# A change to a kernel

A Trainium2 kernel in raw Bass. Each change is traced through the code before it is run; then its result is given, and at the end why.

## The inputs

From the reference program:

~~~python
D_MODEL = 1024
BATCH = 1
SEQ = 256
DEPTH = 2
GRID_W = 64
CTX_LEN = 256
N_MIXERS = 3
NORM_EPS = 1e-6
CHUNK = 64
GLA_HEADS = 4
GLA_KEY = D_MODEL // 2
GLA_VAL = D_MODEL
GLA_DK = GLA_KEY // GLA_HEADS
GLA_DV = GLA_VAL // GLA_HEADS
GLA_RANK = 16
GLA_GATE_NORM = 16.0
GLA_IN = 2 * GLA_KEY + 2 * GLA_VAL + 2 * GLA_RANK
RW_HEAD = 64
RW_HEADS = D_MODEL // RW_HEAD
RW_DECAY_LORA = 64
RW_A_LORA = 64
RW_G_LORA = 160
RW_GN_EPS = 64e-5
MB_INNER = 2 * D_MODEL
MB_HEADDIM = 64
MB_HEADS = MB_INNER // MB_HEADDIM
MB_GROUPS = 4
MB_HPG = MB_HEADS // MB_GROUPS
MB_STATE = 128
MB_BC = MB_GROUPS * MB_STATE
MB_CONV_W = 5
MB_CONV_CH = MB_INNER + 2 * MB_BC
MB_IN = 2 * MB_INNER + 2 * MB_BC + 2 * MB_HEADS
D_FF = 2816
N_EXPERTS = 8
TOP_K = 2
D_FF_EXPERT = 3584
N_GLA = len(range(0, DEPTH, N_MIXERS))
N_RWKV = len(range(1, DEPTH, N_MIXERS))
N_MAMBA = len(range(2, DEPTH, N_MIXERS))
N_DENSE = len(range(0, DEPTH, 2))
N_MOE = len(range(1, DEPTH, 2))
~~~

The reference program's inputs, by name, type and shape:

~~~text
x: float32 [1, 256, 1024]
c: float32 [1, 1024]
ctx: float32 [1, 256, 1024]
c_ctx: float32 [1024]
mod_w: float32 [2, 1024, 6144]
mod_b: float32 [2, 6144]
norm_g: float32 [2, 4, 1024]
gla_w_in: float32 [1, 1024, 3104]
gla_w_g2: float32 [1, 2, 16, 512]
gla_b_g: float32 [1, 2, 512]
gla_norm_g: float32 [1, 256]
gla_w_out: float32 [1, 1024, 1024]
rw_mu: float32 [1, 6, 1024]
rw_w_rkv: float32 [1, 3, 1024, 1024]
rw_w_o: float32 [1, 1024, 1024]
rw_w0: float32 [1, 2, 1024]
rw_w1: float32 [1, 2, 1024, 64]
rw_w2: float32 [1, 2, 64, 1024]
rw_a0: float32 [1, 2, 1024]
rw_a1: float32 [1, 2, 1024, 64]
rw_a2: float32 [1, 2, 64, 1024]
rw_g1: float32 [1, 1024, 160]
rw_g2: float32 [1, 160, 1024]
rw_k_k: float32 [1, 1024]
rw_k_a: float32 [1, 1024]
rw_r_k: float32 [1, 16, 64]
rw_ln_g: float32 [1, 1024]
rw_ln_b: float32 [1, 1024]
mb_w_in: float32 [0, 1024, 5184]
mb_conv_w: float32 [0, 5, 3072]
mb_conv_b: float32 [0, 3072]
mb_dt_bias: float32 [0, 2, 32]
mb_a_log: float32 [0, 2, 32]
mb_d: float32 [0, 32]
mb_norm_g: float32 [0, 2048]
mb_w_out: float32 [0, 2048, 1024]
ff_w_gu: float32 [1, 1024, 5632]
ff_w_d: float32 [1, 2816, 1024]
moe_router: float32 [1, 1024, 8]
moe_w_gu: float32 [1, 8, 1024, 7168]
moe_w_d: float32 [1, 8, 3584, 1024]
~~~

## The kernel

This version passes the check below. Parts that the changes do not touch are left out, as marked.

~~~python
import concourse.bass as bass
from concourse import mybir
from contextlib import ExitStack
import numpy as np
F32 = mybir.dt.float32
ALU = mybir.AluOpType
ACT = mybir.ActivationFunctionType
AX = mybir.AxisListType
P = 128
D = 1024
KT = D // P
SEG = 256
TOK = 2 * SEG
CH = 64
NCH = TOK // CH
EPS = 1e-6
GH, GDK, GDV, GRANK = 4, 128, 256, 16
# ... lines 18 to 20 left out
RING = 6
SLOT = 2048
# ... lines 23 to 25 left out
VEC = {}
# ... lines 27 to 31 left out
HP = D // P
SC = SEG // CH
GW = 64
GRK = 160
# ... lines 36 to 43 stand in the diff
        def sb(name, cols):
            return ctx.enter_context(nc.sbuf_tensor(name, [P, cols], F32))
# ... lines 46 to 52 stand in the diff
        gain = sb("gain", 2 * 4 * 16)
        csil = sb("csil", 16)
        ident = sb("ident", P)
        ones = sb("ones", P)
        chunk_reset = sb("chunk_reset", TOK)
        masks2 = sb("masks2", 2 * P)
        mask_fwd, mask_bwd = masks2[:, 0:P], masks2[:, P:2 * P]
        sq = sb("sq", 2 * TOK)
# ... lines 61 to 68 stand in the diff
            n = 1
            for d in dims:
                n *= d
            assert off + n <= ARENA, (off, n)
            v = arena[:, off:off + n]
            if len(dims) == 2:
                return v.rearrange("p (a b) -> p a b", a=dims[0])
            if len(dims) == 3:
                return v.rearrange("p (a b c) -> p a b c", a=dims[0], b=dims[1])
            return v
# ... lines 79 to 86 left out
        R = at(12288, KT, TOK)
# ... lines 88 to 133 left out
        for d in range(2):
# ... lines 135 to 140 left out
            last = halves(own[12]) if d == 0 else [v[:, :].rearrange("p (a b) -> p a b", a=HP) for v in (std, rstd)]
# ... lines 142 to 144 left out
            WORK[d]["e3"] = X[:, :, CH * (2 + d):CH * (2 + d) + CH]
            WORK[d]["t"], WORK[d]["kka"] = halves(own[7])
            WORK[d]["V"] = WORK[d]["T"]
            WORK[d]["ST"] = X[:, :, CH * d:CH * d + CH]
# ... lines 149 to 176 stand in the diff
            "sq_ready sq_used std_ready nt_ready h_ready post_done "
            "pj pj_out gla_prep_v gla_prep_s kd_t kd_t_out "
            "att att_out att_m sup snew sinter y_out fn_sq fn_ss fn_std fn_done "
# ... lines 180 to 186 stand in the diff
            return mods[:, c:c + 1]
        def pre_gain(layer, sub, k, sg):
            c = (layer * 4 + 2 * sub) * 16 + 2 * k + (1 - sg)
            return gain[:, c:c + 1]
        def post_gain(layer, sub, k, sg):
            c = (layer * 4 + 2 * sub + 1) * 16 + 2 * k + (1 - sg)
# ... lines 193 to 204 stand in the diff
            return bank[:, 0:SEG].rearrange("p (c t) -> p c t", c=SC)
        def tok_cols(sg):
            return slice(SEG * sg, SEG * sg + SEG)
        pe_s = [sem(f"scan_pe{d}") for d in range(2)]
        dv_s = [sem(f"scan_dve{d}") for d in range(2)]
        ac_s = [sem(f"scan_act{d}") for d in range(2)]
# ... lines 211 to 216 stand in the diff
            return [v[:, :, i * 256:i * 256 + width] for i in range(n)]
        chunks, frees, first = [], [], {}
        def stream(name, views, said, start, step):
            first[name] = len(chunks)
# ... lines 221 to 242 left out
        KEY_PJ = [p + 34 for p in PJ1]
        MIX_DONE = [PJ1[sg] + n for sg, ns in enumerate(((1, 18, 42, 50), (1, 18, 42, 50, 58, 60))) for n in ns]
        for sg in range(2):
# ... lines 246 to 252 stand in the diff
            PE_STEPS.append(["NT"] + ["Mrb"] * lat + ["Lak"] + ["Mrk"] * lat + ["Vt", "Bt", "T0", "Kt"]
                            + [x for l in levels for x in [f"X{l}"] + [f"TT{l - 1}"] * (l > 1) + [f"TX{l}"]]
                            + ["W", "TT5", "SA"] + ["y"] * lat + ["U"])
# ... lines 256 to 271 left out
        def slot(cid, k):
            v = ring[:, (cid % RING) * SLOT:(cid % RING + 1) * SLOT]
            return v.rearrange("p (k n) -> p k n", k=k)
        def arrived(eng, cid):
            eng.wait_ge(w_in[cid % RING], 16 * (cid // RING + 1))
        block = ctx.enter_context(nc.Block())
        @block.sync
        def _(sp):
# ... lines 280 to 282 left out
            for n, pack in enumerate(PACKS):
                row = 0
                for name, rows in pack:
# ... lines 286 to 290 left out
                    sp.dma_start(packs[row:row + rows, n, :], v.rearrange("(r c) -> r c", c=P)).then_inc(S["vec_in"], 16)
                    row += rows
            for cid, src in enumerate(chunks):
                if cid >= RING:
                    sp.wait_ge(*frees[cid - RING])
                for lat, name in enumerate(("rw_k1", "rw_o")):
                    if cid == first[name]:
                        for d in range(2):
                            sp.wait_ge(dv_s[d], DVS.before(lat, SC))
                kk, cc = src.shape[1], src.shape[2]
                dst = ring[:, (cid % RING) * SLOT:(cid % RING) * SLOT + kk * cc].rearrange("p (k n) -> p k n", k=kk)
                sp.dma_start(dst, src).then_inc(w_in[cid % RING], 16)
                if cid == RING - 1:
                    sp.wait_ge(S["vec_out"], 3)
                    sp.wait_ge(S["x_t_out"], KT)
                    sp.wait_ge(S["zeroed"], 1)
                    for d in range(2):
# ... lines 308 to 330 stand in the diff
        @block.gpsimd
        def _(pool):
            g = nc.gpsimd
            n = [0]
            def link(ins):
                n[0] += 1
                ins.then_inc(S["p_chain"], 1)
                pool.wait_ge(S["p_chain"], n[0])
            link(g.memset(ident[:, :], 0.0))
            g.affine_select(out=ident[:, :], in_=ident[:, :], compare_op=ALU.not_equal, fill=1.0, base=0,
                            pattern=[[-1, P]], channel_multiplier=1).then_inc(S["consts"], 1)
            g.memset(ones[:, :], 1.0).then_inc(S["consts"], 1)
            link(g.memset(chunk_reset[:, :], 1.0))
            g.memset(chunk_reset[:, ::CH], 0.0).then_inc(S["consts"], 1)
# ... lines 345 to 348 left out
            g.affine_select(out=mask_fwd[:, :], in_=mask_fwd[:, :], compare_op=ALU.is_ge, fill=0.0, base=0,
                            pattern=[[1, P]], channel_multiplier=-1).then_inc(S["consts"], 1)
            g.affine_select(out=mask_bwd[:, :], in_=mask_bwd[:, :], compare_op=ALU.is_ge, fill=0.0, base=0,
                            pattern=[[-1, P]], channel_multiplier=1).then_inc(S["consts"], 1)
            pool.wait_ge(S["consts"], 5)
            link(g.memset(mask_fwd[0:CH, CH:P], 0.0))
            g.memset(mask_bwd[CH:P, 0:CH], 0.0).then_inc(S["consts"], 1)
# ... lines 356 to 359 left out
            for q in range(2):
                rows = slice(CH * q, CH * q + CH)
                def select(v, op, base, mult, pattern):
                    g.affine_select(out=v[rows], in_=v[rows], compare_op=op, fill=0.0, base=base,
                                    pattern=pattern, channel_multiplier=mult).then_inc(S["masks1"], 1)
# ... lines 365 to 387 left out
            for sg in range(2):
# ... lines 389 to 392 left out
                for dst, src in ([(LW1[:, :, CH * d:CH * d + CH], A["rw_w1"][0, d].rearrange("(k p) n -> p k n", p=P)) for d in range(2)]
# ... lines 394 to 397 left out
                    pool.dma_start(dst, src).then_inc(S["rw_small"], 16)
# ... lines 399 to 408 left out
            pool.dma_start(GW2B[0:GRK - P, :], A["rw_g2"][0, P:GRK, :]).then_inc(S["rw_small"], 16)
            pool.wait_ge(S["post_done"], 3 * KT)
            pool.dma_start(RT[:, :, :], A["moe_router"][0].rearrange("(k p) n -> p k n", p=P)).then_inc(S["rt_in"], 16)
# ... lines 412 to 422 stand in the diff
            def norm_stats(n, width):
                for k in range(KT):
# ... lines 425 to 427 left out
            pe.wait_ge(S["consts"], 6)
            pe.wait_ge(S["vec_in"], 16 * sum(len(p) for p in PACKS))
            for n, pack in enumerate(PACKS):
                rows = sum(r for _, r in pack)
                T.transpose(ps[6][:, n * P:n * P + rows], packs[0:rows, n, :], ident[0:rows, 0:rows]).then_inc(S["vec_t"], 1)
# ... lines 433 to 439 left out
            def modulation():
                bank = ps[6]
# ... lines 442 to 608 left out
            def segment(sg):
# ... lines 610 to 626 left out
                if sg:
                    project(first["rw_r1"], mix(sg), SEG, 4)
                    src = mix(sg)
# ... lines 630 to 633 left out
            def scan(lat, i):
                bank = [ps[4 * d:4 * d + 4] for d in range(2)]
# ... lines 636 to 707 left out
            for p in range(HP):
# ... lines 709 to 711 left out
                T.matmul(by_chunk(ps[p % 2]), HEAD_ONES[:, :], U1[:, :, p, :], start=True, stop=True).then_inc(S["b_mm"], 1)
# ... lines 713 to 717 left out
            for p in range(HP):
# ... lines 719 to 723 left out
                if p >= 2:
                    pe.wait_ge(S["o_in"], p - 1)
# ... lines 726 to 728 left out
            pe.wait_ge(S["o_in"], HP)
            for i in range(4):
                arrived(pe, first["rw_o"] + i)
                w = slot(first["rw_o"] + i, KT)
                for j in range(2):
                    b = next_bank()
                    for k in range(KT):
# ... lines 736 to 746 stand in the diff
                        ins = T.transpose(ps[2 * t + q][:, (k % 4) * P:(k % 4) * P + P], H3[:, k, t * P:t * P + P], ident[:, :])
                    ins.then_inc(S["h_tm"], 1)
            pe.wait_ge(S["rt_in"], 16)
# ... lines 750 to 753 left out
            ins.then_inc(S["logits"], 1)
            pe.wait_ge(S["sel"], 1)
            T.matmul(ps[5][:, 0:NE], BEFORE[:, :], SEL[:, 0, :], start=True, stop=True)
            T.matmul(ps[5][:, NE:2 * NE], ones[:, :], SEL[:, 0, :], start=True, stop=False)
            T.matmul(ps[5][:, NE:2 * NE], BEFORE[:, :], SEL[:, 1, :], start=False, stop=True)
            for t in range(2):
                ins = T.matmul(ps[5][:, 2 * NE:3 * NE], ones[:, :], SEL[:, t, :], start=(t == 0), stop=(t == 1))
# ... lines 761 to 829 stand in the diff
                for q in range(2):
                    for k in range(4 * q, 4 * q + 4):
                        ins = T.transpose(ps[2 * t + q][:, (k % 4) * P:(k % 4) * P + P],
                                          X[:, k, SEG + t * P:SEG + t * P + P], ident[:, :])
                    ins.then_inc(S["out_t"], 1)
        @block.scalar
        def _(act):
            C = nc.scalar
            n_link = [0]
            def link(ins):
                n_link[0] += 1
                ins.then_inc(S["s_chain"], 1)
                act.wait_ge(S["s_chain"], n_link[0])
            def norm_stats(n, src, width):
                for k in range(KT):
                    if KT * n + k >= 2:
                        act.wait_ge(S["sq_used"], KT * n + k - 1)
                    C.activation(sq[:, (k % 2) * TOK:(k % 2) * TOK + width], src[:, k, :], ACT.Square).then_inc(S["sq_ready"], 1)
                act.wait_ge(S["sq_used"], KT * n + KT)
                C.activation(std[:, 0:width], ps[7][:, 0:width], ACT.Sqrt, scale=1.0 / D, bias=EPS).then_inc(S["std_ready"], 1)
# ... lines 850 to 857 left out
            for k in range(KT):
                act.wait_ge(S["x_t"], k + 1)
                C.copy(X[:, k, :], ps[k % 6][:, :]).then_inc(S["x_t_out"], 1)
            act.wait_ge(S["vec_out"], 3)
            for n, name in enumerate(("c", "c_ctx")):
                C.activation(csil[:, n::2], vecs[:, VEC[name]:VEC[name] + KT], ACT.Silu).then_inc(S["csil"], 1)
# ... lines 864 to 868 left out
            def empty(dst, func=ACT.Copy, rows=P, width=TOK, **kw):
# ... lines 870 to 872 left out
                src = ps[n % 6][0:rows, 0:width]
                if len(dst.shape) == 3:
                    src = src.rearrange("p (c t) -> p c t", c=SC)
                C.activation(dst, src, func, **kw).then_inc(S["pj_out"], 1)
# ... lines 877 to 881 left out
            def prep(d, between):
# ... lines 883 to 885 left out
                for h in range(GH):
                    col = VEC["gla_b_g"] + GH * d + h
# ... lines 888 to 892 left out
                C.activation(E[:, :, :], E[:, :, :], ACT.Ln, bias=1.0).then_inc(S["gla_prep_s"], 1)
                between(1)
                act.wait_ge(S["gla_prep_v"], 5 * d + 1)
                C.activation(E[:, :, :], LA[:, :, :], ACT.Exp, scale=1.0 / 16).then_inc(S["gla_prep_s"], 1)
                between(2)
                act.wait_ge(S["gla_prep_v"], 5 * d + 2)
                C.activation(E[:, :, :], LA[:, :, :], ACT.Exp, scale=-1.0 / 16).then_inc(S["gla_prep_s"], 1)
                between(3)
                act.wait_ge(S["gla_prep_v"], 5 * d + 4)
                C.activation(E[:, :, :], LA[:, :, :], ACT.Exp, scale=-1.0 / 16).then_inc(S["gla_prep_s"], 1)
# ... lines 903 to 910 left out
            for h in range(GH):
                act.wait_ge(S["sinter"], 2 * (NCH - 1) * (h + 1))
                for vt in range(2):
                    C.copy(Y1[:, 2 * h + vt, :], ps[2 + vt][:, :]).then_inc(S["y_out"], 1)
            act.wait_ge(S["y_out"], 2 * GH)
            for h in range(GH):
                for vt in range(2):
                    if h >= 1:
                        act.wait_ge(S["fn_ss"], 2 * h)
                    C.activation(sq[:, vt * TOK:vt * TOK + TOK], Y1[:, 2 * h + vt, :], ACT.Square).then_inc(S["fn_sq"], 1)
# ... lines 921 to 923 left out
                C.activation(std[:, :], ps[h % 2][:, :], ACT.Sqrt, scale=1.0 / GDV, bias=EPS).then_inc(S["fn_std"], 1)
# ... lines 925 to 931 left out
            for p in range(FT // 2):
                for j in range(2):
# ... lines 934 to 937 left out
                    C.activation(SIL[:, n % 4, :], ps[4 * (p % 2) + j][:, :], ACT.Silu).then_inc(S["ff_sil"], 1)
            act.wait_ge(S["ffd"], FT // 2)
            for k in range(KT):
                C.copy(O2[:, k, :], ps[k][:, :]).then_inc(S["ffd_out"], 1)
# ... lines 942 to 945 left out
            def norm_root(sg, p):
                act.wait_ge(S["kn_max"], HP * sg + p + 1)
                q = slice((p % 2) * TOK, (p % 2) * TOK + SEG)
                C.activation(ntmp[:, q], ntmp[:, q], ACT.Sqrt).then_inc(S["kn_sqrt"], 1)
            def segment(sg):
# ... lines 951 to 953 left out
                for hid, func, base, dst in ((WL, ACT.Tanh, "rw_w0", SG), (AL, ACT.Copy, "rw_a0", AA)):
                    empty(hid[:, :], func, width=SEG)
                    for d in range(2):
                        for p in range(HP):
                            col = VEC[base] + HP * d + p
                            empty(pairs(dst[d], p), ACT.Sigmoid, width=SEG, bias=vecs[:, col:col + 1])
                for p in range(HP):
# ... lines 961 to 964 left out
                    col = VEC["rw_k_k"] + p
                    C.activation(sq[:, (p % 2) * TOK:(p % 2) * TOK + SEG], ps[n % 6][:, 0:SEG], ACT.Square,
                                 scale=vecs[:, col:col + 1]).then_inc(S["k_sq"], 1)
# ... lines 968 to 981 left out
            def before_scan(g):
                for d in range(2):
                    w = WORK[d]
                    act.wait_ge(pre_v[d], 3 * g + 2)
                    C.activation(w["e1"], w["e1"], ACT.Exp, scale=-DECAY).then_inc(pre_s[d], 1)
                    C.activation(w["e3"], w["sum"], ACT.Exp, scale=DECAY).then_inc(pre_s[d], 1)
                    act.wait_ge(pre_s[d], 3 * g + 2)
                    C.activation(w["e2"], w["sum"], ACT.Exp, scale=-DECAY).then_inc(pre_s[d], 1)
            def scan(lat, i):
                def step(d, dst, src, func, scale, need):
                    for c, n in need:
                        act.wait_ge(c.sems[d], c.value(lat, i, n))
                    C.activation(dst, src, func, scale=scale).then_inc(ac_s[d], 1)
# ... lines 995 to 1041 left out
            for p in range(HP):
# ... lines 1043 to 1045 left out
                C.activation(sq[:, (p % 2) * TOK:(p % 2) * TOK + SEG], pairs(YY, p), ACT.Square).then_inc(S["var_sq"], 1)
# ... lines 1047 to 1049 left out
                C.activation(std[:, 0:SEG], ps[4 + p % 2][:, 0:SEG], ACT.Sqrt, scale=1.0 / CH, bias=64e-5).then_inc(S["var_std"], 1)
# ... lines 1051 to 1055 left out
            norm_stats(7, X[:, :, tok_cols(1)], SEG)
            modulate(4, H3, 1, 1, (1,))
            for n in range(4):
                act.wait_ge(S["h_tm"], n + 1)
                C.copy(HTM[:, n // 2, 512 * (n % 2):512 * (n % 2) + 512], ps[n][:, :]).then_inc(S["h_tm_out"], 1)
            act.wait_ge(S["ex_in"], 1)
# ... lines 1062 to 1088 stand in the diff
                C.copy(OT[:, n // 2, 512 * (n % 2):512 * (n % 2) + 512], ps[n][:, :]).then_inc(S["out_c"], 1)
        @block.vector
        def _(dve):
            Vv = nc.vector
            n_link = [0]
            def link(ins):
                n_link[0] += 1
                ins.then_inc(S["v_chain"], 1)
                dve.wait_ge(S["v_chain"], n_link[0])
# ... lines 1098 to 1149 left out
            for d in range(2):
# ... lines 1151 to 1161 left out
                last = CH - 1 if d == 0 else 0
# ... lines 1163 to 1184 left out
            for h in range(GH):
# ... lines 1186 to 1195 left out
                Vv.tensor_tensor(ATT[:, h % 2, :], ATT[:, h % 2, :], ATB[:, :], ALU.add).then_inc(S["att_m"], 1)
# ... lines 1197 to 1269 left out
            def segment(sg):
# ... lines 1271 to 1273 left out
                for j in (1, 4, 2, 3, 0, 5)[:4 + 2 * sg]:
# ... lines 1275 to 1278 left out
                    for k in range(KT):
                        col = VEC["rw_mu"] + KT * j + k
# ... lines 1281 to 1285 left out
            def keys(sg):
                if sg == 0:
                    link(Vv.tensor_scalar(KAM[:, :], vecs[:, VEC["rw_k_a"]:VEC["rw_k_a"] + HP], -1.0, 1.0, ALU.mult, ALU.add))
                for p in range(HP + 1):
# ... lines 1290 to 1295 left out
                    if p >= 1:
# ... lines 1297 to 1303 left out
                        col = VEC["rw_k_k"] + o
# ... lines 1305 to 1325 left out
            def scan(lat, i):
# ... lines 1327 to 1329 left out
                def over(v):
# ... lines 1331 to 1344 left out
                def add(d, dst, a, b, *what):
                    need(d, *what)
                    Vv.tensor_tensor(dst, a, b, ALU.add).then_inc(dv_s[d], 1)
# ... lines 1348 to 1375 left out
                for d in range(2):
                    mult(d, blocks(w[d]["TT"]), blocks(w[d]["NT"]), over2(LM[0][d]), (ACS, "NT"))
                    need(d)
                    Vv.tensor_tensor(w[d]["TT"], over2(ident[:, :], HP), w[d]["TT"], ALU.subtract).then_inc(dv_s[d], 1)
# ... lines 1380 to 1433 left out
            for p in range(HP):
                dve.wait_ge(S["b_mm"], p + 1)
                Vv.tensor_tensor(VT[:, :, p, :], VT[:, :, p, :], bank3(p % 2), ALU.mult).then_inc(S["b_out"], 1)
            for p in range(HP):
                dve.wait_ge(S["mean_mm"], p + 1)
                Vv.scalar_tensor_tensor(YY[:, :, p, :], bank3(2 + p % 2), -1.0 / CH, YY[:, :, p, :],
                                        ALU.mult, ALU.add).then_inc(S["mean_sub"], 1)
            for p in range(HP):
# ... lines 1442 to 1447 left out
                link(Vv.tensor_scalar(y, y, vecs[:, gc:gc + 1], vecs[:, bc:bc + 1], ALU.mult, ALU.add))
                dve.wait_ge(S["b_out"], p + 1)
                link(Vv.tensor_tensor(y, y, VT[:, :, p, :], ALU.add))
                dve.wait_ge(S["gate_mm"], p + 1)
                Vv.tensor_tensor(y, y, bank3(6 + p % 2), ALU.mult).then_inc(S["o_in"], 1)
# ... lines 1453 to 1459 stand in the diff
                other = LOG[:, t, :].unsqueeze(1).to_broadcast([P, NE, NE])
                link(Vv.tensor_tensor(GT[:, t, :, :], other, mine, ALU.is_gt))
                link(Vv.tensor_tensor(EQ[:, t, :, :], other, mine, ALU.is_equal))
                link(Vv.tensor_tensor(EQ[:, t, :, :], EQ[:, t, :, :], TRI[:, :, :], ALU.mult))
                link(Vv.tensor_tensor(GT[:, t, :, :], GT[:, t, :, :], EQ[:, t, :, :], ALU.add))
                link(Vv.reduce_sum(SEL[:, t, :], GT[:, t, :, :], axis=AX.X))
                link(Vv.reduce_max(MX[:, t:t + 1], LOG[:, t, :], axis=AX.X))
            for t in range(2):
                ins = Vv.tensor_scalar(EXL[:, t, :], LOG[:, t, :], MX[:, t:t + 1], None, ALU.subtract)
            ins.then_inc(S["ex_in"], 1)
# ... lines 1470 to 1515 stand in the diff
        "rw_g2", "rw_k_k", "rw_k_a", "rw_r_k", "rw_ln_g", "rw_ln_b", "ff_w_gu", "ff_w_d", "moe_router", "moe_w_gu",
        "moe_w_d"]
# ... lines 1518 to 1529 left out
~~~

## The check

Each version is built for the chip and then run in the instruction-level simulator with its race detector on. The run must end, and the outputs must be finite and agree with the reference within bounds. A version can fail by a data race, a semaphore race, a deadlock, NaN or inf, wrong values, a read of memory that it has not written, or a refusal by the build. The simulator fills memory that was never written with NaN and refuses most reads of bytes that still belong to an earlier tile. The race detector takes semaphore waits and drains, with what follows from them, as order. Queue order serves between TensorE's matmuls and transposes, except in the row-tile case below; on another engine it does not order a compute instruction's write after an earlier compute instruction's read, whatever the distance. It also counts as data races, when nothing orders them, two engines on one PSUM bank and 32-partition quadrant, reads included; two matmuls from different row tiles of one tiling mode into one bank and quadrant; and two Pool instructions in which different Q7 cores both read or both write the same 16 partitions, the cores being counted from each operand's start partition. A wait on an engine's compute instruction covers its earlier compute instructions. Most reads of SBUF or PSUM bytes last written under another tensor's name are refused, padding included.

## Change 1, to the kernel above

~~~diff
--- before.py
+++ after.py
@@ -36,8 +36,15 @@
 DECAY = float(np.exp(-0.5))
 N_MASKS = 2 * (5 + 6 * 2 * 2)
 NE, FE = 8, 3584
-UNITS = FE // 512 * 4 + FE // SEG
-assert UNITS % RING == 0
+CAP = 112
+PARTS = -(-SEG // CAP)
+MORE_ITEMS = (PARTS - 1) * NE
+GCOLS = 896
+GT_N = GCOLS // P
+GROUPS = FE // GCOLS
+GU_UNITS, GU_RING, GU_SLOT = 2 * GROUPS * 4, 8, 2 * GCOLS
+WD_UNITS, WD_RING, WD_SLOT = FE // SEG, 7, 2 * D
+assert GU_UNITS % GU_RING == 0 and WD_UNITS % WD_RING == 0
 def hybrid_backbone(nc, A, out):
     ctx = ExitStack()
     with ctx:
@@ -46,7 +53,9 @@
         def sem(name):
             return ctx.enter_context(nc.semaphore(name))
         X = sb("x_stream", KT * TOK)[:, :].rearrange("p (k t) -> p k t", k=KT)
-        ring = sb("weight_ring", RING * SLOT)
+        ARENA = 32000
+        ring_arena = sb("ring_arena", RING * SLOT + ARENA)
+        ring, arena = ring_arena[:, 0:RING * SLOT], ring_arena[:, RING * SLOT:]
         vecs = sb("vecs", 3 * P)
         mods = sb("mods", 2 * 96)
         totals = sb("totals", NCH)
@@ -61,8 +70,6 @@
         std = sb("std", TOK)
         rstd = sb("rstd", TOK)
         ntmp = sb("ntmp", 2 * TOK)
-        ARENA = 32000
-        arena = sb("arena", ARENA)
         banks = ctx.enter_context(nc.psum_tensor("banks", [P, 8 * 512], F32))
         ps = [banks[:, 512 * i:512 * i + 512] for i in range(8)]
         def at(off, *dims):
@@ -149,28 +156,30 @@
         U1 = at(4096, SC, HP, CH)
         GW2A, GW2B = at(18432, D), at(19456, D)
         O3 = at(20480, KT, SEG)
-        H3 = at(0, KT, SEG)
-        HTM = at(2048, 2, D)
-        XG = at(4096, KT, P)
-        HX = at(5120, FE // P, P)
-        SX = at(8704, 2, 512)
-        HH = at(9728, 2, 512)
-        YS = at(10752, D)
-        PG = at(11776, 2, P)
-        PW = at(12032, 2, P)
-        PWT = at(12288, SEG)
-        YA = at(12544, KT, SEG)
-        RT = at(14592, KT, NE)
-        LOG = at(14656, 2, NE)
-        SEL, CMB, RK0, RK1, EXL = (at(14672 + 16 * n, 2, NE) for n in range(5))
-        GT, EQ = at(14752, 2, NE, NE), at(14880, 2, NE, NE)
-        TRI = at(15008, NE, NE)
-        SLOTS = at(15072, P)
-        BEFORE = at(15200, P)
-        MX = at(15328, 2)
-        MORE = at(15330, 3 * NE)
-        OT = at(15360, 2, D)
-        more_i = at(17408, 2 * NE + 1).bitcast(mybir.dt.int32)
+        H3 = at(2048, KT, SEG)
+        HTM = at(4096, 2, D)
+        XG = at(6144, KT, CAP)
+        HX = at(7040, FE // P, CAP)
+        SX = at(10176, GT_N, CAP)
+        YS = at(10960, D)
+        PG = at(11984, 2, CAP)
+        PW = at(12208, 2, CAP)
+        PWT = at(12432, SEG)
+        YA = at(12688, KT, SEG)
+        RT = at(14736, KT, NE)
+        LOG, SEL, EXL, RK0 = (at(14800 + 16 * n, 2, NE) for n in range(4))
+        CMB, RK = (at(14864 + 16 * PARTS * n, 2, PARTS * NE) for n in range(2))
+        GT, EQ = at(14960, 2, NE, NE), at(15088, 2, NE, NE)
+        TRI = at(15216, NE, NE)
+        SLOTS = at(15280, P)
+        BEFORE = at(15408, P)
+        MX = at(15536, 2)
+        OT = at(15600, 2, D)
+        OVER, BELOW, COUNT = (masks2[:, 16 * n:16 * n + MORE_ITEMS] for n in range(3))
+        EXPERT = masks2[:, 48:48 + MORE_ITEMS].bitcast(mybir.dt.int32)
+        more_i = masks2[:, 64:64 + 2 * MORE_ITEMS + 1].bitcast(mybir.dt.int32)
+        gu_slots = [ring_arena[:, GU_SLOT * i:GU_SLOT * i + GU_SLOT] for i in range(GU_RING)]
+        wd_slots = [arena[:, 17664 + WD_SLOT * i:17664 + WD_SLOT * i + WD_SLOT] for i in range(WD_RING)]
         S = {n: sem(n) for n in (
             "x_in vec_in small_in consts zeroed "
             "ff_mm x_t x_t_out vec_t vec_out csil mod_mm mod_acc mod_part mod_out "
@@ -180,7 +189,7 @@
             "ff_sil ff_hid ffd ffd_out "
             "rw_small mix_ready k_sq kn_mm kn_max kn_sqrt kn_rcp kn_done masks1 "
             "st_zero off_zero u_ready b_mm b_out mean_mm mean_sub var_sq var_mm var_std yn gate_mm o_in "
-            "h_tm h_tm_out rt_in logits ex_in ex_out sel pos route pg xg xg_out sil hh tr tr_out yd_out sc sc_out moe_w "
+            "h_tm h_tm_out rt_in logits ex_in ex_out sel pos route pg xg xg_out sil hh pwt pwt_out yd_out sc sc_out gu_used wd_used "
             "v_chain s_chain p_chain out_t out_c stored").split()}
         def mod(layer, j, k, sg):
             c = 96 * layer + 2 * (8 * j + k) + (1 - sg)
@@ -193,12 +202,12 @@
             return gain[:, c:c + 1]
         def second_items(eng, item):
             eng.wait_ge(S["route"], 1)
-            with eng.Fori(0, NE) as e:
-                over = eng.value_load(more_i[0:1, bass.ds(e, 1)], min_val=0, max_val=1)
-                n = eng.value_load(more_i[0:1, bass.ds(e + NE, 1)], min_val=NE, max_val=2 * NE)
+            with eng.Fori(0, MORE_ITEMS) as x:
+                over = eng.value_load(more_i[0:1, bass.ds(x, 1)], min_val=0, max_val=1)
+                n = eng.value_load(more_i[0:1, bass.ds(x + MORE_ITEMS, 1)], min_val=NE, max_val=NE + MORE_ITEMS)
                 with eng.If(over > 0):
-                    item(e, n)
-            return eng.value_load(more_i[0:1, 2 * NE:2 * NE + 1], min_val=NE, max_val=2 * NE)
+                    item(x, n)
+            return eng.value_load(more_i[0:1, 2 * MORE_ITEMS:2 * MORE_ITEMS + 1], min_val=NE, max_val=NE + MORE_ITEMS)
         def two_banks(b):
             return banks[:, 512 * b:512 * b + 1024].rearrange("p (a b) -> p a b", a=HP)
         def by_chunk(bank):
@@ -211,6 +220,8 @@
         pre_v = [sem(f"pre_dve{d}") for d in range(2)]
         pre_s = [sem(f"pre_act{d}") for d in range(2)]
         w_in = [sem(f"w_in{i}") for i in range(RING)]
+        gu_in = [sem(f"gu_in{i}") for i in range(GU_RING)]
+        wd_in = [sem(f"wd_in{i}") for i in range(WD_RING)]
         N_SMALL = 2
         def cols256(w, n, width=256):
             v = w.rearrange("(k p) n -> p k n", p=P)
@@ -246,7 +257,6 @@
             for n, name in ((1, "k"), (2, "v"), (0, "r"))[:2 + sg]:
                 stream(f"rw_{name}{sg}", cols256(rkv[n], 4), "pj", PJ1[sg] + 34 + 8 * "kvr".index(name), 2)
         stream("rw_o", cols256(A["rw_w_o"][0], 4), "pj", PROJ_END[1], 2)
-        cid_moe = len(chunks)
         levels = range(1, 6)
         PE_STEPS, DV_STEPS, AC_STEPS = [], [], []
         for lat in range(2):
@@ -308,23 +318,24 @@
                         sp.dma_start(W2[16 * d:16 * d + 16, d, :], A["gla_w_g2"][0, d]).then_inc(S["small_in"], 16)
             gu, wd = A["moe_w_gu"][0], A["moe_w_d"][0]
             def expert(e, n):
-                u = 0
-                for j in range(FE // 512):
+                for g in range(GROUPS):
                     for half in range(2):
-                        for kh in range(2):
-                            col = half * FE + 512 * j
-                            src = gu[e, :, col:col + 512].rearrange("(k p) n -> p k n", p=P)[:, 4 * kh:4 * kh + 4, :]
-                            sp.wait_ge(S["moe_w"], UNITS * n + u + 1)
-                            sp.dma_start(slot(cid_moe + u, 4), src).then_inc(w_in[(cid_moe + u) % RING], 16)
-                            u += 1
-                for i in range(FE // SEG):
-                    src = wd[e, SEG * i:SEG * i + SEG, :].rearrange("(k p) n -> p k n", p=P)
-                    sp.wait_ge(S["moe_w"], UNITS * n + u + 1)
-                    sp.dma_start(slot(cid_moe + u, 2), src).then_inc(w_in[(cid_moe + u) % RING], 16)
-                    u += 1
+                        col = half * FE + GCOLS * g
+                        for kp in range(4):
+                            u = 8 * g + 4 * half + kp
+                            src = gu[e, 256 * kp:256 * kp + 256, col:col + GCOLS].rearrange("(k p) n -> p k n", p=P)
+                            sp.wait_ge(S["gu_used"], GU_UNITS * n + u + 1)
+                            sp.dma_start(gu_slots[u % GU_RING].rearrange("p (k n) -> p k n", k=2), src).then_inc(gu_in[u % GU_RING], 16)
+                for u in range(WD_UNITS):
+                    src = wd[e, SEG * u:SEG * u + SEG, :].rearrange("(k p) n -> p k n", p=P)
+                    sp.wait_ge(S["wd_used"], WD_UNITS * n + u + 1)
+                    sp.dma_start(wd_slots[u % WD_RING].rearrange("p (k n) -> p k n", k=2), src).then_inc(wd_in[u % WD_RING], 16)
             with sp.Fori(0, NE) as e:
                 expert(e, e)
-            second_items(sp, expert)
+            def more(x, n):
+                e = sp.value_load(EXPERT[0:1, bass.ds(x, 1)], min_val=0, max_val=NE - 1)
+                expert(e, n)
+            second_items(sp, more)
             sp.wait_ge(S["out_c"], 4)
             sp.dma_start(out[0].rearrange("(t p) d -> p t d", p=P), OT[:, :, :]).then_inc(S["stored"], 16)
             sp.wait_ge(S["stored"], 16)
@@ -412,11 +423,16 @@
             link(g.memset(TRI[:, :, :], 1.0))
             link(g.memset(BEFORE[:, :], 1.0))
             link(g.memset(YA[:, :, :], 0.0))
+            link(g.memset(YS[0:CAP, :], 0.0))
+            link(g.memset(PWT[0:CAP, :], 0.0))
             g.affine_select(out=TRI[:, :, :], in_=TRI[:, :, :], compare_op=ALU.is_gt, fill=0.0, base=0,
                             pattern=[[1, NE], [-1, NE]], channel_multiplier=0).then_inc(S["consts"], 1)
             g.affine_select(out=BEFORE[:, :], in_=BEFORE[:, :], compare_op=ALU.is_gt, fill=0.0, base=0,
                             pattern=[[1, P]], channel_multiplier=-1).then_inc(S["consts"], 1)
             g.iota(SLOTS[:, :], pattern=[[1, P]], base=0, channel_multiplier=0, allow_small_or_imprecise_dtypes=True).then_inc(S["consts"], 1)
+            pool.wait_ge(S["o_in"], HP)
+            pool.wait_ge(S["b_mm"], HP)
+            g.iota(EXPERT, pattern=[[0, PARTS - 1], [1, NE]], base=0, channel_multiplier=0).then_inc(S["consts"], 1)
         @block.tensor
         def _(pe):
             T = nc.tensor
@@ -736,11 +752,13 @@
                         ins = T.matmul(by_chunk(b), w[:, k, j * P:j * P + P], YY[:, :, k, :],
                                        start=(k == 0), stop=(k == KT - 1))
                     ins.then_inc(S["pj"], 1)
+            T.transpose(ps[7][:, 0:P], ident[:, :], ident[:, :]).then_inc(S["gu_used"], GU_RING)
             pe.wait_ge(S["pj_out"], tile[0])
             norm_stats(6, SEG)
             norm_stats(7, SEG)
+            T.transpose(ps[5][:, 0:P], ident[:, :], ident[:, :]).then_inc(S["wd_used"], WD_RING)
             pe.wait_ge(S["h_ready"], 5 * KT)
-            pe.wait_ge(S["consts"], 9)
+            pe.wait_ge(S["consts"], 10)
             for t in range(2):
                 for q in range(2):
                     for k in range(4 * q, 4 * q + 4):
@@ -761,69 +779,64 @@
             ins.then_inc(S["pos"], 1)
             pe.wait_ge(S["h_tm_out"], 4)
             pe.wait_ge(S["route"], 1)
-            T.transpose(ps[7][:, 0:P], ident[:, :], ident[:, :]).then_inc(S["moe_w"], RING)
-            def unit(n, u, k):
-                v = cid_moe + u
-                pe.wait_ge(w_in[v % RING], 16 * (v // RING + 1) + 16 * (UNITS // RING) * n)
-                return slot(v, k)
+            def scatter(n, q):
+                if q < 2:
+                    pe.wait_ge(S["yd_out"], 2 * n)
+                    pe.wait_ge(S["pwt_out"], n)
+                else:
+                    pe.wait_ge(S["sc_out"], 4 * n + q - 1)
+                for k in (2 * q, 2 * q + 1):
+                    ins = T.matmul(ps[4 + q % 2][:, (k % 2) * SEG:(k % 2) * SEG + SEG], YS[0:CAP, k * P:k * P + P],
+                                   PWT[0:CAP, :], start=True, stop=True)
+                ins.then_inc(S["sc"], 1)
             def item(n):
                 pe.wait_ge(S["pg"], 4 * n + 4)
+                pe.wait_ge(S["pwt_out"], n)
+                pe.wait_ge(S["sc_out"], 4 * n)
                 for q in range(2):
-                    pe.wait_ge(S["tr_out"], 7 * n)
                     for k in range(4 * q, 4 * q + 4):
                         for t in range(2):
-                            ins = T.matmul(ps[4 + q][:, (k % 4) * P:(k % 4) * P + P], HTM[:, t, k * P:k * P + P],
+                            ins = T.matmul(ps[4 + q][:, (k % 4) * CAP:(k % 4) * CAP + CAP], HTM[:, t, k * P:k * P + P],
                                            PG[:, t, :], start=(t == 0), stop=(t == 1))
                     ins.then_inc(S["xg"], 1)
-                pe.wait_ge(S["yd_out"], 2 * n)
+                for g in range(GROUPS):
+                    for half in range(2):
+                        pe.wait_ge(S["sil" if half == 0 else "hh"], 2 * GROUPS * n + 2 * g)
+                        for kp in range(4):
+                            u = 8 * g + 4 * half + kp
+                            pe.wait_ge(gu_in[u % GU_RING], 16 * (u // GU_RING + 1) + 16 * (GU_UNITS // GU_RING) * n)
+                            if g == 0 and half == 0 and kp % 2 == 0:
+                                pe.wait_ge(S["xg_out"], 2 * n + kp // 2 + 1)
+                            w = gu_slots[u % GU_RING].rearrange("p (k n) -> p k n", k=2)
+                            for c, kk in [(c, kk) for c in range(GT_N) for kk in range(2)]:
+                                bank = ps[2 * half + c // 4]
+                                for h in range(2):
+                                    ins = T.matmul(bank[CH * h:CH * h + CH, (c % 4) * CAP:(c % 4) * CAP + CAP],
+                                                   w[:, kk, c * P + CH * h:c * P + CH * h + CH], XG[:, 2 * kp + kk, :],
+                                                   start=(kp == 0 and kk == 0 and c % 4 == 0), stop=(kp == 3 and kk == 1),
+                                                   skip_group_check=True)
+                            ins.then_inc(S["gu_used"], 1)
+                    scatter(n, g)
+                pe.wait_ge(S["sc_out"], 4 * n + 3)
                 for t in range(2):
-                    ins = T.transpose(ps[6][:, t * P:t * P + P], PW[:, t, :], ident[:, :])
-                ins.then_inc(S["xg"], 1)
-                pe.wait_ge(S["xg_out"], 3 * n + 3)
-                pe.wait_ge(S["sc_out"], 4 * n)
-                u = 0
-                def turn(j):
-                    pe.wait_ge(S["hh"], 7 * n + j + 1)
-                    if j >= 2:
-                        pe.wait_ge(S["tr_out"], 7 * n + j - 1)
-                    for q in range(4):
-                        ins = T.transpose(ps[4 + j % 2][:, q * P:q * P + P], HH[:, j % 2, q * P:q * P + P], ident[:, :])
-                    ins.then_inc(S["tr"], 1)
-                for j in range(7):
-                    if j >= 2:
-                        pe.wait_ge(S["hh"], 7 * n + j - 1)
-                    for half in range(2):
-                        for kh in range(2):
-                            w = unit(n, u, 4)
-                            for k in range(4):
-                                kk = 4 * kh + k
-                                ins = T.matmul(ps[2 * (j % 2) + half][:, :], XG[:, kk, :], w[:, k, :],
-                                               start=(kk == 0), stop=(kk == KT - 1))
-                            ins.then_inc(S["moe_w"], 1)
-                            u += 1
-                    if j >= 1:
-                        turn(j - 1)
-                turn(6)
-                for i in range(FE // SEG):
-                    w = unit(n, u, 2)
-                    if i % 2 == 0:
-                        pe.wait_ge(S["tr_out"], 7 * n + i // 2 + 1)
+                    ins = T.transpose(ps[4][0:CAP, t * P:t * P + P], PW[:, t, :], ident[:, :])
+                ins.then_inc(S["pwt"], 1)
+                for u in range(WD_UNITS):
+                    pe.wait_ge(wd_in[u % WD_RING], 16 * (u // WD_RING + 1) + 16 * (WD_UNITS // WD_RING) * n)
+                    pe.wait_ge(S["hh"], 2 * GROUPS * n + 2 * ((2 * u + 1) // GT_N) + 2)
+                    w = wd_slots[u % WD_RING].rearrange("p (k n) -> p k n", k=2)
                     for k in range(2):
                         for h in range(2):
-                            ins = T.matmul(ps[6 + h][:, :], HX[:, 2 * i + k, :], w[:, k, 512 * h:512 * h + 512],
-                                           start=(i == 0 and k == 0), stop=(i == FE // SEG - 1 and k == 1))
-                    ins.then_inc(S["moe_w"], 1)
-                    u += 1
-                pe.wait_ge(S["yd_out"], 2 * n + 2)
-                for k in range(KT):
-                    ins = T.matmul(ps[k // 2][:, (k % 2) * SEG:(k % 2) * SEG + SEG], YS[:, k * P:k * P + P], PWT[:, :],
-                                   start=True, stop=True)
-                    if k % 2:
-                        ins.then_inc(S["sc"], 1)
+                            ins = T.matmul(ps[6 + h][0:CAP, :], HX[:, 2 * u + k, :], w[:, k, 512 * h:512 * h + 512],
+                                           start=(u == 0 and k == 0), stop=(u == WD_UNITS - 1 and k == 1))
+                    ins.then_inc(S["wd_used"], 1)
             with pe.Fori(0, NE) as e:
                 item(e)
-            items = second_items(pe, lambda e, n: item(n))
+            items = second_items(pe, lambda x, n: item(n))
             pe.wait_ge(S["sc_out"], 4 * items)
+            for q in range(4):
+                scatter(items, q)
+            pe.wait_ge(S["sc_out"], 4 * items + 4)
             norm_stats(8, SEG)
             pe.wait_ge(S["post_done"], 4 * KT)
             for t in range(2):
@@ -1062,27 +1075,22 @@
             C.activation(EXL[:, :, :], EXL[:, :, :], ACT.Exp).then_inc(S["ex_out"], 1)
             def item(n):
                 for q in range(2):
-                    act.wait_ge(S["xg"], 3 * n + q + 1)
-                    C.copy(XG[:, 4 * q:4 * q + 4, :], ps[4 + q][:, :].rearrange("p (a b) -> p a b", a=4)).then_inc(S["xg_out"], 1)
-                act.wait_ge(S["xg"], 3 * n + 3)
-                C.copy(PWT[:, :], ps[6][:, 0:SEG]).then_inc(S["xg_out"], 1)
-                for j in range(8):
-                    if j < 7:
-                        act.wait_ge(S["moe_w"], RING + UNITS * n + 4 * j + 2)
-                        if j >= 2:
-                            act.wait_ge(S["hh"], 7 * n + j - 1)
-                        C.activation(SX[:, j % 2, :], ps[2 * (j % 2)][:, :], ACT.Silu).then_inc(S["sil"], 1)
-                    if j >= 1:
-                        act.wait_ge(S["tr"], 7 * n + j)
-                        C.copy(HX[:, 4 * (j - 1):4 * j, :], ps[4 + (j - 1) % 2][:, :].rearrange("p (a b) -> p a b", a=4))\
-                            .then_inc(S["tr_out"], 1)
-                act.wait_ge(S["moe_w"], RING + UNITS * (n + 1))
+                    act.wait_ge(S["xg"], 2 * n + q + 1)
+                    C.copy(XG[:, 4 * q:4 * q + 4, :], ps[4 + q][:, 0:4 * CAP].rearrange("p (a b) -> p a b", a=4))                        .then_inc(S["xg_out"], 1)
+                for g in range(GROUPS):
+                    act.wait_ge(S["gu_used"], GU_RING + GU_UNITS * n + 8 * g + 4)
+                    act.wait_ge(S["hh"], 2 * GROUPS * n + 2 * g)
+                    C.activation(SX[:, 0:4, :], ps[0][:, 0:4 * CAP].rearrange("p (a b) -> p a b", a=4), ACT.Silu).then_inc(S["sil"], 1)
+                    C.activation(SX[:, 4:7, :], ps[1][:, 0:3 * CAP].rearrange("p (a b) -> p a b", a=3), ACT.Silu).then_inc(S["sil"], 1)
+                act.wait_ge(S["pwt"], n + 1)
+                C.copy(PWT[0:CAP, :], ps[4][0:CAP, 0:SEG]).then_inc(S["pwt_out"], 1)
+                act.wait_ge(S["wd_used"], WD_RING + WD_UNITS * (n + 1))
                 for h in range(2):
-                    C.copy(YS[:, 512 * h:512 * h + 512], ps[6 + h][:, :]).then_inc(S["yd_out"], 1)
+                    C.copy(YS[0:CAP, 512 * h:512 * h + 512], ps[6 + h][0:CAP, :]).then_inc(S["yd_out"], 1)
             with act.Fori(0, NE) as e:
                 item(e)
-            items = second_items(act, lambda e, n: item(n))
-            act.wait_ge(S["sc_out"], 4 * items)
+            items = second_items(act, lambda x, n: item(n))
+            act.wait_ge(S["sc_out"], 4 * items + 4)
             norm_stats(8, YA, SEG)
             for n in range(4):
                 act.wait_ge(S["out_t"], n + 1)
@@ -1453,7 +1461,7 @@
             post(6, O3, SEG, 1, 0, (1,))
             normalise(7, 4, X[:, :, tok_cols(1)], SEG)
             dve.wait_ge(S["logits"], 1)
-            dve.wait_ge(S["consts"], 9)
+            dve.wait_ge(S["consts"], 10)
             link(Vv.tensor_copy(LOG[:, :, :], ps[4][:, 0:2 * NE].rearrange("p (a b) -> p a b", a=2)))
             for t in range(2):
                 mine = LOG[:, t, :].unsqueeze(2).to_broadcast([P, NE, NE])
@@ -1470,46 +1478,51 @@
             Vv.tensor_scalar(SEL[:, :, :], SEL[:, :, :], 1.5, None, ALU.is_lt).then_inc(S["sel"], 1)
             dve.wait_ge(S["sel"], 1)
             dve.wait_ge(S["ex_out"], 1)
-            link(Vv.tensor_tensor(CMB[:, :, :], SEL[:, :, :], EXL[:, :, :], ALU.mult))
-            link(Vv.reduce_sum(MX[:, :], CMB[:, :, :], axis=AX.X))
+            link(Vv.tensor_tensor(EXL[:, :, :], SEL[:, :, :], EXL[:, :, :], ALU.mult))
+            link(Vv.reduce_sum(MX[:, :], EXL[:, :, :], axis=AX.X))
             link(Vv.reciprocal(MX[:, :], MX[:, :]))
-            link(Vv.tensor_tensor(CMB[:, :, :], CMB[:, :, :], MX[:, :].unsqueeze(2).to_broadcast([P, 2, NE]), ALU.mult))
+            for q in range(PARTS):
+                link(Vv.tensor_tensor(CMB[:, :, NE * q:NE * q + NE], EXL[:, :, :], MX[:, :].unsqueeze(2).to_broadcast([P, 2, NE]), ALU.mult))
             dve.wait_ge(S["pos"], 1)
             link(Vv.scalar_tensor_tensor(RK0[:, :, :], ps[5][:, 0:2 * NE].rearrange("p (a b) -> p a b", a=2), 1.0,
                                          SEL[:, :, :], ALU.add, ALU.mult))
-            link(Vv.tensor_scalar(RK0[:, :, :], RK0[:, :, :], -1.0, None, ALU.add))
-            link(Vv.tensor_scalar(RK1[:, :, :], RK0[:, :, :], -float(P), None, ALU.add))
-            over, last, tmp = MORE[:, 0:NE], MORE[:, NE:2 * NE], MORE[:, 2 * NE:3 * NE]
-            link(Vv.memset(tmp, 1.0))
-            link(Vv.tensor_scalar(over, ps[5][:, 2 * NE:3 * NE], P + 0.5, None, ALU.is_gt))
-            link(Vv.tensor_tensor_scan(last, tmp, over, float(NE), ALU.mult, ALU.add))
-            link(Vv.tensor_copy(more_i[:, 2 * NE:2 * NE + 1], last[:, NE - 1:NE]))
-            link(Vv.tensor_tensor(tmp, last, over, ALU.subtract))
-            link(Vv.tensor_copy(more_i[:, 0:NE], over))
-            Vv.tensor_copy(more_i[:, NE:2 * NE], tmp).then_inc(S["route"], 1)
+            for q in range(PARTS):
+                link(Vv.tensor_scalar(RK[:, :, NE * q:NE * q + NE], RK0[:, :, :], -1.0 - float(CAP * q), None, ALU.add))
+            for q in range(PARTS - 1):
+                link(Vv.tensor_scalar(OVER[:, NE * q:NE * q + NE], ps[5][:, 2 * NE:3 * NE], CAP * (q + 1) + 0.5, None, ALU.is_gt))
+            link(Vv.memset(BELOW, 1.0))
+            link(Vv.tensor_tensor_scan(COUNT, BELOW, OVER, float(NE), ALU.mult, ALU.add))
+            link(Vv.tensor_copy(more_i[:, 2 * MORE_ITEMS:2 * MORE_ITEMS + 1], COUNT[:, MORE_ITEMS - 1:MORE_ITEMS]))
+            link(Vv.tensor_tensor(BELOW, COUNT, OVER, ALU.subtract))
+            link(Vv.tensor_copy(more_i[:, 0:MORE_ITEMS], OVER))
+            Vv.tensor_copy(more_i[:, MORE_ITEMS:2 * MORE_ITEMS], BELOW).then_inc(S["route"], 1)
             dve.wait_ge(S["route"], 1)
-            def item(part, e, n):
-                rk = (RK0, RK1)[part]
-                dve.wait_ge(S["sc_out"], 4 * n)
-                dve.wait_ge(S["xg"], 3 * n)
+            def add_out(n, q):
+                dve.wait_ge(S["sc"], 4 * n + q + 1)
+                v = YA[:, 2 * q:2 * q + 2, :]
+                Vv.tensor_tensor(v, v, ps[4 + q % 2][:, :].rearrange("p (a b) -> p a b", a=2), ALU.add).then_inc(S["sc_out"], 1)
+            def item(x, n):
+                dve.wait_ge(S["xg"], 2 * n)
+                dve.wait_ge(S["pwt"], n)
                 for t in range(2):
-                    pos = rk[:, t, :][:, bass.ds(e, 1)]
-                    wt = CMB[:, t, :][:, bass.ds(e, 1)]
-                    Vv.tensor_scalar(PG[:, t, :], SLOTS[:, :], pos, None, ALU.is_equal).then_inc(S["pg"], 1)
-                    Vv.tensor_scalar(PW[:, t, :], SLOTS[:, :], pos, wt, ALU.is_equal, ALU.mult).then_inc(S["pg"], 1)
-                for j in range(7):
-                    dve.wait_ge(S["sil"], 7 * n + j + 1)
-                    dve.wait_ge(S["moe_w"], RING + UNITS * n + 4 * j + 4)
-                    if j >= 2:
-                        dve.wait_ge(S["tr"], 7 * n + j - 1)
-                    Vv.tensor_tensor(HH[:, j % 2, :], SX[:, j % 2, :], ps[2 * (j % 2) + 1][:, :], ALU.mult).then_inc(S["hh"], 1)
-                for q in range(4):
-                    dve.wait_ge(S["sc"], 4 * n + q + 1)
-                    v = YA[:, 2 * q:2 * q + 2, :]
-                    Vv.tensor_tensor(v, v, ps[q][:, :].rearrange("p (a b) -> p a b", a=2), ALU.add).then_inc(S["sc_out"], 1)
+                    pos = RK[:, t, :][:, bass.ds(x, 1)]
+                    wt = CMB[:, t, :][:, bass.ds(x, 1)]
+                    Vv.tensor_scalar(PG[:, t, :], SLOTS[:, 0:CAP], pos, None, ALU.is_equal).then_inc(S["pg"], 1)
+                    Vv.tensor_scalar(PW[:, t, :], SLOTS[:, 0:CAP], pos, wt, ALU.is_equal, ALU.mult).then_inc(S["pg"], 1)
+                for g in range(GROUPS):
+                    dve.wait_ge(S["sil"], 2 * GROUPS * n + 2 * g + 2)
+                    dve.wait_ge(S["gu_used"], GU_RING + GU_UNITS * n + 8 * g + 8)
+                    t0 = GT_N * g
+                    Vv.tensor_tensor(HX[:, t0:t0 + 4, :], SX[:, 0:4, :], ps[2][:, 0:4 * CAP].rearrange("p (a b) -> p a b", a=4),
+                                     ALU.mult).then_inc(S["hh"], 1)
+                    Vv.tensor_tensor(HX[:, t0 + 4:t0 + 7, :], SX[:, 4:7, :], ps[3][:, 0:3 * CAP].rearrange("p (a b) -> p a b", a=3),
+                                     ALU.mult).then_inc(S["hh"], 1)
+                    add_out(n, g)
             with dve.Fori(0, NE) as e:
-                item(0, e, e)
-            second_items(dve, lambda e, n: item(1, e, n))
+                item(e, e)
+            items = second_items(dve, item)
+            for q in range(4):
+                add_out(items, q)
             post(8, YA, SEG, 1, 1, (1,))
 _INS = ["x", "c", "ctx", "c_ctx", "mod_w", "mod_b", "norm_g", "gla_w_in", "gla_w_g2", "gla_b_g", "gla_norm_g",
         "gla_w_out", "rw_mu", "rw_w_rkv", "rw_w_o", "rw_w0", "rw_w1", "rw_w2", "rw_a0", "rw_a1", "rw_a2", "rw_g1",
~~~

### Trace

1. The diff, hunk by hunk.
- Constants: CAP 112, PARTS 3, MORE_ITEMS 16, GCOLS 896, GT_N 7, GROUPS 4, GU_UNITS 32 with ring 8 and slot 1792, WD_UNITS 14 with ring 7 and slot 2048. Both divisibility asserts hold.
- `ring` and `arena` become one tensor, `ring_arena`.
- The MoE layout moves; the overflow tables move into `masks2`.
- Semaphores `tr`, `tr_out`, `moe_w` go; `pwt`, `pwt_out`, `gu_used`, `wd_used`, `gu_in`, `wd_in` come.
- `second_items` runs over x in 0..15.
- SP: new weight streams. Pool: memsets of YS and PWT, iota of EXPERT. PE, ACT, DVE: new item, with the scatter delayed by one item.

2. Layout. H3 is 2048..4096, HTM to 6144, XG (896) to 7040, HX (3136) to 10176, SX (784) to 10960, YS to 11984, PG to 12208, PW to 12432, PWT to 12688, YA to 14736, RT to 14800, four 16-wide tables to 14864, CMB and RK (48 each) to 14960, GT to 15088, EQ to 15216, TRI to 15280, SLOTS to 15408, BEFORE to 15536, MX to 15538, OT 15600..17648. The wd slots run 17664..32000, exactly ARENA. The gu slots take 14336 columns: the 12288 of the ring and arena 0..2048, just below H3. In `masks2`, OVER, BELOW, COUNT, EXPERT and `more_i` (64..97) are disjoint. Nothing overlaps.

3. Can weight DMAs land on live bytes? The `gu_used` release follows the last `rw_o` matmul on PE, which also waited `o_in` for HP. The skill's PSUM page says matmuls complete in program order, so ring reads are over. The users of arena 0..2048 stand partly in left-out lines. O3 at 20480 lies under wd slots 1 and 2; `wd_used` is released only after `norm_stats(7, SEG)`, whose squares read X after post 6. ACT's wait for that is in left-out lines.

4. Pool's new writes. They follow `pool.wait_ge(S["post_done"], 3 * KT)`. YS and PWT memsets are linked before later `consts` increments. EXPERT is the tenth; PE and DVE now wait 10. SP reads EXPERT after `route`, which DVE raises after 10. EXPERT has 16 elements and the pattern gives 2 times 8. `o_in` and `b_mm` cover the last printed readers in the RWKV tail before the `rw_o` matmuls.

5. Weight rings. `gu_used` starts at 8; unit u of item n waits for 32n+u+1, which is consumption of unit u-8. PE waits `gu_in` at 16(u//8+1)+64n: for n=1, u=31 that is 128, the slot's eighth DMA. `wd_used` starts at 7; u=7 of item 0 needs 8, the first consumption. At most one DMA per slot semaphore is in flight. SP issues all 32 gu units before wd units, as PE consumes them, so no cycle closes there.

6. Gate/up accumulation. `start` is set only at kp=0, kk=0, c%4==0, separately for h=0 and h=1. The skill's PSUM page says such a matmul clears the bits over the whole bank in the quadrants written. Here c=0 clears bank 0 or 2, partitions 0..63 then 64..127; c=1..3 find clear bits and overwrite, and c=4 does the same for bank 1 or 3. Later kk and kp add. K is 128, so one row tile; the halves are different quadrants.

7. PE against ACT and DVE on banks 0..3. At g, half 0 waits `sil` at 8n+2g, half 1 waits `hh` at 8n+2g. ACT waits `gu_used` at 8+32n+8g+4, and DVE at +8. For n=0, g=3: `sil` 6, `hh` 6, `gu_used` 36 and 40. SX rewrite waits `hh` at 8n+2g. HX rewrite in item n+1 waits a `gu_used` that PE raises after item n's down matmuls. All closed.

8. Banks 4 and 5. XG products wait `sc_out` 4n and `pwt_out` n. Scatter 0 uses bank 4 after `xg_out` 2n+2, waited at kp=2. Scatter 2 waits `sc_out` 4n+1, scatter 3 waits 4n+2, the PWT transpose waits 4n+3. Item 0 scatters zeros from the memsets. XG in the first group waits 2n+1 for rows 0..3 and 2n+2 for 4..7.

9. YS, PWT and banks 6, 7. ACT's PWT copy waits `pwt` n+1, after the scatters of item n in PE order; YS waits `wd_used` 7+14(n+1). The next down product is behind scatter 0's `yd_out` 2n+2. HX tile 2u+1 at u=13 needs `hh` 8n+8. PG and PW rewrites wait `xg` 2n and `pwt` n. YA's add in item n is behind `sc`, behind PE's `sc_out` 4n wait, so its own earlier write is ordered.

10. Could the delayed scatter deadlock? DVE at g=0 waits `sc` 4n+1; PE's scatter 0 itself waits only for ACT's results of item n-1. Group 1's half 1 needs `hh` 8n+2, raised before that add. The tail: PE waits 4·items, scatters four times, DVE adds four times, ACT waits 4·items+4. It drains.

11. The second pass. RK columns 0..7 hold part 0, 8..15 part 1, 16..23 part 2. OVER column x stands for part x//8+1 of expert x%8. SP loads EXPERT[x], the right expert. DVE runs `second_items(dve, item)`, so `pos = RK[:, t, :][:, bass.ds(x, 1)]` with x=0 reads part 0 rather than column 8. Nothing adds NE. An expert with 113 or more tokens would have its first 112 added again and the 113th onwards dropped. This is a genuine index fault, finite, with no race.

12. Is that path reached? It needs `ps[5][:, 2 * NE:3 * NE]` above 112.5 for some expert. With 256 tokens and TOP_K 2 over 8 experts the mean load is 64; 112 is 44% of all tokens. The inputs' router loads are not printed. If no load passes 112, OVER is all zero, `more_i` gives items=8, every `If` is skipped, and the first pass uses columns e correctly for both RK and CMB.

13. Operands. HX takes one SBUF and one PSUM input, within the PSUM page's limit of one. The release transposes go to ps[7] and ps[5], whose earlier readers PE has waited out via `o_in` and `pj_out`.

14. Weighing. Synchronisation, layout and accumulation close. The one fault is step 11's missing offset, which yields wrong values only when an expert is given more than 112 tokens. With a mean of 64, that load seems somewhat less likely than not, so a narrow pass is forecast, with F the clear alternative. The riskiest new access, weights landing in arena 0..2048, rests on the `gu_used` release after the `rw_o` matmuls.

Verdict before the run: it passes the check (chance of passing: 57 in 100).

### Result

The version passed the check.

## Why change 1 passed

A near version failed with a data race:

~~~text
PsumBankConflict: PSUM bank conflict (core 0): Activation READ(banks) and the earlier PE WRITE(banks) both use PSUM bank 4, partitions 0-31, and nothing orders them: the earlier instruction is PE instruction #6154 and engine Activation is only synchronized with PE instructions through #6150.
Prior Instruction I-8681 :  PE Matmult out=[dt.float32@banks_set+2384:[[4096, 128], [1, 112]]] in=[dt.float32@ring_arena_set+24384:[[44288, 128], [1, 112]], dt.float32@ring_arena_set+17792:[[44288, 128], [1, 128]]] start_tensor_calc=False stop_tensor_calc=True tile_size=(128, 128) tile_position=(0, 0)  update:S[xg]++1
[cut]
~~~

From that version to this one (the hunks that bear on the fault; 4 others are left out):

~~~diff
--- before.py
+++ after.py
@@ -794,8 +794,8 @@
                 pe.wait_ge(S["pwt_out"], n)
                 pe.wait_ge(S["sc_out"], 4 * n)
-                for q in range(4):
-                    for k in (2 * q, 2 * q + 1):
+                for q in range(2):
+                    for k in range(4 * q, 4 * q + 4):
                         for t in range(2):
-                            ins = T.matmul(ps[4 + q // 2][:, (k % 4) * CAP:(k % 4) * CAP + CAP], HTM[:, t, k * P:k * P + P],
+                            ins = T.matmul(ps[4 + q][:, (k % 4) * CAP:(k % 4) * CAP + CAP], HTM[:, t, k * P:k * P + P],
                                            PG[:, t, :], start=(t == 0), stop=(t == 1))
                     ins.then_inc(S["xg"], 1)
@@ -1076,8 +1075,7 @@
             C.activation(EXL[:, :, :], EXL[:, :, :], ACT.Exp).then_inc(S["ex_out"], 1)
             def item(n):
-                for q in range(4):
-                    act.wait_ge(S["xg"], 4 * n + q + 1)
-                    C.copy(XG[:, 2 * q:2 * q + 2, :], ps[4 + q // 2][:, (q % 2) * 2 * CAP:(q % 2) * 2 * CAP + 2 * CAP]
-                           .rearrange("p (a b) -> p a b", a=2)).then_inc(S["xg_out"], 1)
+                for q in range(2):
+                    act.wait_ge(S["xg"], 2 * n + q + 1)
+                    C.copy(XG[:, 4 * q:4 * q + 4, :], ps[4 + q][:, 0:4 * CAP].rearrange("p (a b) -> p a b", a=4))                        .then_inc(S["xg_out"], 1)
                 for g in range(GROUPS):
                     act.wait_ge(S["gu_used"], GU_RING + GU_UNITS * n + 8 * g + 4)
~~~

The near version broke at the gather into XG. PE fills banks 4 and 5 while ACT empties them, and the check counts two engines on one PSUM bank and quadrant as a race even on different columns. The PSUM skill page gives the same hazard.

The present loop, `for q in range(2)` with `ps[4 + q]`, gives each increment of `xg` a whole bank: four values of k, two t, eight matmuls. ACT's `act.wait_ge(S["xg"], 2 * n + q + 1)` therefore covers every gather write to the bank it reads.

The near version raised `xg` for each half bank (`ps[4 + q // 2]`, two values of k). Column 2384 is 4·512 + 3·112, so the named write is k=3 in bank 4; it carries `xg`++, the second increment. ACT was synchronized only through #6150, four matmuls before #6154. That fits its first copy, released by the first `xg`, reading columns of k=0 and 1 while PE wrote k=2 and 3.

Reuse is held by `pe.wait_ge(S["xg_out"], 2 * n + kp // 2 + 1)`: kp=2 demands both copies before `scatter` writes bank 4. The next item's gather waits on `sc_out` 4n and `pwt_out` n.

On a chip. No chip run of this version is shown, and a pass in the simulator leaves that open.

The trace in hindsight. The forecast was right. Step 8 decided the bank question, but only partly. It closed reuse by PE and never stated ACT's `xg` wait or that one increment covers a whole bank, which is the point the near version broke.

Step 11 is false where it says "the 113th onwards dropped" for every larger load. Above 224 tokens, x = expert + 8 also runs and reads part 1, so tokens 113 to 224 are added and those from 225 are dropped. The missing offset itself stands in the passing version; the pass shows only that these inputs did not expose it beyond the bounds. The loads are not printed, and no run with a load known to be above 112 is shown.

Step 3 rested on left-out lines, and step 14 guessed the loads, which step 12 had left open. The pass settles the ordering doubts in the simulator only.

To carry over. When PSUM evacuation is split or merged, check that each semaphore increment covers every write to the bank and quadrants that its reader opens, not just the columns read, unless the writes it leaves out wait for that read. When an overflow loop reuses a first-pass body, check its index base too.
